# A change to a kernel

A Trainium2 kernel in raw Bass. Each change is traced through the code before it is run; then its result is given, and at the end why.

## The inputs

From the reference program:

~~~python
D_MODEL = 1024
BATCH = 1
SEQ = 512
DEPTH = 2
DEC_BATCH = 8
DEC_SEQ = 4
PAST_LEN = 1024
PAGE_SIZE = 128
N_RET_LAYERS = DEPTH // 2
N_ATTN_LAYERS = DEPTH - N_RET_LAYERS
RET_HEADS = 4
RET_DK = D_MODEL // RET_HEADS
RET_DV = 2 * D_MODEL // RET_HEADS
RET_CHUNK = 128
N_HEADS = 16
N_KV_HEADS = 4
HEAD_DIM = 64
GROUP = N_HEADS // N_KV_HEADS
WINDOW = 128
D_FF = ((8 * D_MODEL // 3 + 255) // 256) * 256
ROPE_THETA = 10000.0
EPS = 1e-6
NEG_INF = -1e30
kernel_name = "yoco_retention_swa_sink_decoder_step"
_drawn_inputs = setup_inputs
def setup_inputs(seed: int = 0) -> dict:
    key = jax.random.key(seed)
    ks = jax.random.split(key, 20)
    f32 = jnp.float32
    res = (2.0 * DEPTH) ** -0.5
    w_cache = min(WINDOW, PAST_LEN)
    nrm = lambda k, shape, s: jax.random.normal(k, shape, f32) * s
    return {
        "x_prompt": nrm(ks[0], (BATCH, SEQ, D_MODEL), 1.0),
        "x_sample": nrm(ks[1], (DEC_BATCH, DEC_SEQ, D_MODEL), 1.0),
        "state_ret": nrm(ks[2], (N_RET_LAYERS, DEC_BATCH, RET_HEADS, RET_DK, RET_DV), 0.1),
        "cache_k": nrm(ks[3], (DEC_BATCH, w_cache, N_KV_HEADS, HEAD_DIM), 1.0),
        "cache_v": nrm(ks[4], (DEC_BATCH, w_cache, N_KV_HEADS, HEAD_DIM), 1.0),
        "ln_ret": 1.0 + nrm(ks[5], (N_RET_LAYERS, D_MODEL), 0.02),
        "w_ret_in": nrm(ks[6], (N_RET_LAYERS, D_MODEL, 2 * RET_HEADS * RET_DK + 2 * RET_HEADS * RET_DV), D_MODEL ** -0.5),
        "w_ret_out": nrm(ks[7], (N_RET_LAYERS, RET_HEADS * RET_DV, D_MODEL), res * (RET_HEADS * RET_DV) ** -0.5),
        "ln_ffn": 1.0 + nrm(ks[8], (DEPTH, D_MODEL), 0.02),
        "w_ffn_in": nrm(ks[9], (DEPTH, D_MODEL, 2 * D_FF), D_MODEL ** -0.5),
        "w_ffn_out": nrm(ks[10], (DEPTH, D_FF, D_MODEL), res * D_FF ** -0.5),
        "ln_kv": 1.0 + nrm(ks[11], (D_MODEL,), 0.02),
        "w_kv": nrm(ks[12], (D_MODEL, 2 * N_KV_HEADS * HEAD_DIM), D_MODEL ** -0.5),
        "k_norm": 1.0 + nrm(ks[13], (HEAD_DIM,), 0.02),
        "ln_attn": 1.0 + nrm(ks[14], (N_ATTN_LAYERS, D_MODEL), 0.02),
        "w_q": nrm(ks[15], (N_ATTN_LAYERS, D_MODEL, N_HEADS * HEAD_DIM), D_MODEL ** -0.5),
        "q_norm": 1.0 + nrm(ks[16], (N_ATTN_LAYERS, HEAD_DIM), 0.02),
        "sinks": nrm(ks[17], (N_ATTN_LAYERS, N_HEADS), 0.5),
        "w_o": nrm(ks[18], (N_ATTN_LAYERS, N_HEADS * HEAD_DIM, D_MODEL), res * (N_HEADS * HEAD_DIM) ** -0.5),
    }
def setup_inputs(seed=0):
    import zlib
    import numpy as np
    out = dict(_drawn_inputs(seed))
    spreads = {}
    factors = {'ln_ffn': 5.123,
     'ln_kv': 7.949,
     'k_norm': 7.92,
     'ln_attn': 31.042,
     'q_norm': 26.661,
     'sinks': 200.0}
    for name, (base, spread) in spreads.items():
        noise = np.random.default_rng([zlib.crc32(name.encode()), seed]).standard_normal(out[name].shape)
        drawn = base * np.exp(spread * noise) if base else spread * noise
        out[name] = jnp.asarray(drawn.astype(out[name].dtype))
    for name, factor in factors.items():
        out[name] = (out[name] * factor).astype(out[name].dtype)
    return out
~~~

## The kernel

This version passes the check below. Parts that the changes do not touch are left out, as marked.

~~~python
from contextlib import ExitStack
import numpy as np
import concourse.bass as bass
from concourse import mybir
F32 = mybir.dt.float32
F32R = mybir.dt.float32r
ACT = mybir.ActivationFunctionType
ALU = mybir.AluOpType
AX = mybir.AxisListType
P = 128
D = 1024
KT = D // P
B, TD = 8, 4
NS_TOK = B * TD
SEQ = 512
NCH = SEQ // P
T = NS_TOK + SEQ
HT = T // 2
RH, DK, DV = 4, 256, 512
FF = 2816
NH, NKV, HD = 16, 4, 64
# ... lines 22 to 26 left out
RET_BLOCKS = 16
RET_FIRST = 4
N_FFN0 = RH * RET_BLOCKS
FFN_BLOCKS = sum(2 * p + KT for p in ROUNDS)
N_ATT = N_FFN0 + FFN_BLOCKS
# ... lines 32 to 34 left out
C_REP4 = 512
# ... lines 36 to 39 left out
C_EPS = C_BMASK + 8
C_SEL = C_EPS + 1
C_TS = C_SEL + 4 * 32
C_MASK = C_TS + 4 * 32
NC_FIX = C_MASK + 256
G_RET, G_FFN0, G_FFN1, G_KV, G_ATT, G_KN, G_QN = 0, 8, 16, 24, 32, 40, 41
G_SINK = 42
G_SINKS = G_SINK + NH
NG = G_SINKS + NKV
# ... lines 49 to 59 left out
A_QT, A_KTT, A_VT, A_COSA, A_SINA = 0, 4352, 5440, 6720, 7264
A_KCT, A_VCACHE, A_NRM, A_SMASK = 7808, 9856, 11904, 14080
A_KC = (11904, 12928)
A_S, A_PT = (11904, 12960), 6720
A_PS, A_PPT = (7808, 8832, 11904), (12960, 9856)
# ... lines 65 to 67 left out
S_AT = ((1, 0), (4, 0), (5, 0), (4, 384))
# ... lines 69 to 76 left out
class Index:
    def __init__(self, c, *terms):
        self.c, self.terms = c, terms
    def __add__(self, n):
        return Index(self.c + n, *self.terms)
    def loop(self, stride, i):
        return Index(self.c, *self.terms, (stride, i))
    def half(self):
        return Index(self.c // 2, *[(s // 2, i) for s, i in self.terms])
    def times(self, m):
        return Index(self.c * m, *[(s * m, i) for s, i in self.terms])
    @property
    def v(self):
        out = self.c
        for s, i in self.terms:
            out = i * s + out
        return out
class Chain:
    def __init__(self, eng, sem):
        self.eng, self.sem, self.at = eng, sem, Index(0)
        self.k = 0
    def link(self, ins):
        ins.then_inc(self.sem, 1)
        self.k += 1
        self.eng.wait_ge(self.sem, (self.at + self.k).v)
# ... lines 102 to 110 left out
BIAS = 4
OUT_BIAS = 2
def build(nc, A):
    with ExitStack() as ctx:
        sb = lambda n, s, d=F32: ctx.enter_context(nc.sbuf_tensor(n, s, d))
        sem = lambda n: ctx.enter_context(nc.semaphore(n))
        x = sb("x", [P, KT, T])
        xg_hi, xg_lo = sb("xg_hi", [P, KT, T], F32R), sb("xg_lo", [P, KT, T], F32R)
        pr_hi, pr_lo = sb("pr_hi", [P, KT, T], F32R), sb("pr_lo", [P, KT, T], F32R)
        w_raw = sb("w_raw", [P, 2, BLK])
        w_hi, w_lo = sb("w_hi", [P, 4, BLK], F32R), sb("w_lo", [P, 4, BLK], F32R)
        rstd, sqsum, sq = sb("rstd", [P, T]), sb("sqsum", [P, T]), sb("sq", [P, T])
        rstd_tok = sb("rstd_tok", [P, 8])
        cst, gain = sb("cst", [P, NC_FIX]), sb("gain", [P, NG])
        arena = sb("arena", [P, ARENA])
        s_hi, s_lo = sb("s_hi", [P, 2, DV], F32R), sb("s_lo", [P, 2, DV], F32R)
        v_stack = sb("v_stack", [P, DV], F32R)
# ... lines 128 to 133 stand in the diff
        w_hi_done, w_lo_done, blocks = sem("w_hi_done"), sem("w_lo_done"), sem("blocks")
        gain_in, cst_in, table_in = sem("gain_in"), sem("cst_in"), sem("table_in")
        xg_hi_done, xg_lo_done = sem("xg_hi_done"), sem("xg_lo_done")
        pg_hi_done, pg_lo_done = sem("pg_hi_done"), sem("pg_lo_done")
        x_done, sumsq_done = sem("x_done"), sem("sumsq_done")
        stat_mm, stat_sqrt, rstd_done = sem("stat_mm"), sem("stat_sqrt"), sem("rstd_done")
        gp_chain, v_chain, a_chain = sem("gp_chain"), sem("v_chain"), sem("a_chain")
        x_in, x_squared, dec_in = [sem(f"x_in{k}") for k in range(KT // 2)], sem("x_squared"), sem("dec_in")
        v_sum, v_evac, v_centred = sem("v_sum"), sem("v_evac"), sem("v_centred")
        qk_evac, gate_evac, out_evac = sem("qk_evac"), sem("gate_evac"), sem("out_evac")
        krep_done, ktr_done, scores_done = sem("krep_done"), sem("ktr_done"), sem("scores_done")
        ktok_done, masked_done, pstate_mm, pstate_evac = sem("ktok_done"), sem("masked_done"), sem("pstate_mm"), sem("pstate_evac")
        inner_done, o_evac = sem("inner_done"), sem("o_evac")
        khi_done, kmask_done, vrep_mm, vhi_done, vlo_done = sem("khi_done"), sem("kmask_done"), sem("vrep_mm"), sem("vhi_done"), sem("vlo_done")
        qhi_done, qlo_done, qm_zero = sem("qhi_done"), sem("qlo_done"), sem("qm_zero")
        s_in, s_hi_done, s_lo_done = [sem(f"s_in{s}") for s in range(S_SLOTS)], sem("s_hi_done"), sem("s_lo_done")
        pst_out = sem("pst_out")
        state_read, upd_done, s_new, s_out = sem("state_read"), sem("upd_done"), sem("s_new"), [sem(f"s_out{s}") for s in range(S_SLOTS)]
        cross_evac, so_done, gate_pre, gate_act, gate_kept = sem("cross_evac"), sem("so_done"), sem("gate_pre"), sem("gate_act"), sem("gate_kept")
        so_centred, so_sqrt, so_normed, so_turned = sem("so_centred"), sem("so_sqrt"), sem("so_normed"), sem("so_turned")
        so_mixed, so_hi, so_lo = sem("so_mixed"), sem("so_hi"), sem("so_lo")
        osq_done, osqsum_done = sem("osq_done"), sem("osqsum_done")
        var_mm, var_sqrt, mixed, mixed_hi, mixed_lo = sem("var_mm"), sem("var_sqrt"), sem("mixed"), sem("mixed_hi"), sem("mixed_lo")
# ... lines 157 to 162 stand in the diff
        kout_mm, kout_done, copies, y_out, caches_out = sem("kout_mm"), sem("kout_done"), sem("copies"), sem("y_out"), sem("caches_out")
        def ar(off, *shape):
            n = int(np.prod(shape))
            v = arena[:, off:off + n]
            if len(shape) == 2:
                v = v.rearrange("p (a b) -> p a b", a=shape[0])
            if len(shape) == 3:
                v = v.rearrange("p (a b c) -> p a b c", a=shape[0], b=shape[1])
            return v
        two = lambda ap: ap.rearrange("p (s t) -> p s t", s=2)
        pair = lambda c: ps[:, 2 * c:2 * c + 2, 0:HT]
        ident, ones, ones64, rot = (cst[:, o:o + P] for o in (C_IDENT, C_ONES, C_ONES64, C_ROT))
        eps = cst[:, C_EPS:C_EPS + 1]
        g_col = lambda o, k: gain[:, o + k:o + k + 1]
        tok = lambda t: slice(0, P) if t == 0 else slice(NS_TOK + P * (t - 1), NS_TOK + P * t)
# ... lines 178 to 180 left out
        v_cen = ar(A_VC, NCH, DV)
        k_tok = ar(A_KTOK, NCH, DK)
# ... lines 183 to 185 left out
        pst = ar(A_TMP, 2, DV)
        cross = arena[0:64, A_CROSS:A_CROSS + DV]
        so_tok = arena[0:32, A_CROSS:A_CROSS + DV]
        tmp = ar(A_TMP, 2, T)
        osum = ar(A_TMP, 2, SEQ)
        dec = arena[:, A_DEC:A_DEC + SEQ]
        sel_h = arena[0:64, A_SEL:A_SEL + 32]
        gate_s, o_s = ar(A_GATE_S, 4, NS_TOK), ar(A_O_S, 4, NS_TOK)
        v_sums = small[:, 0:8]
        so_sum, so_var = small[0:32, 8:9], small[0:32, 9:10]
        k_rep = ar(A_TMP, 2, P)
        k_st = arena[:, A_TMP + 256:A_TMP + 512]
# ... lines 198 to 203 stand in the diff
            def weights(n):
                if n.terms or n.c >= 2:
                    sp.wait_ge(w_lo_done, (n + (-1)).v)
                src = A["w"][bass.ds(n.v, 1)].rearrange("a p n -> (a p) n") if n.terms else A["w"][n.c]
                sp.dma_start(w_raw[:, n.c % 2, :], src).then_inc(w_in[n.c % 2], 16)
            def state(one, h, b):
                if one.terms or one.c or b >= S_SLOTS:
                    sp.wait_ge(s_out[b % S_SLOTS], (one.times(B // S_SLOTS) + b // S_SLOTS).times(16).v)
                src = A["state"][b][bass.ds(h, 1)].rearrange("a (t p) e -> (a p) t e", p=P)
                sp.dma_start(s_buf[:, b % S_SLOTS, :, :], src).then_inc(s_in[b % S_SLOTS], 16)
            def head(one, h, last_head):
                n = one.times(RET_BLOCKS) + RET_FIRST
# ... lines 216 to 239 left out
            n0 = N_FFN0 + 2
# ... lines 241 to 243 left out
        def split_hi(act, n):
            act.wait_ge(w_in[n.c % 2], (n.half() + 1).times(16).v)
            act.wait_ge(blocks, (n + 1).v)
# ... lines 247 to 251 left out
        def product(pe, bank_pair, w_of, n_k, mov, tail=None, halves=(0, 1)):
            hi, lo = mov
            for k in range(n_k):
                if tail is not None:
                    tail(k)
                for w, xs in ((0, (hi, lo)), (1, (hi,))):
                    for xi, xm in enumerate(xs):
                        for s in halves:
                            last = pe.matmul(ps[:, 2 * bank_pair + s, 0:HT], w_of(w, k), xm[:, k, s * HT:(s + 1) * HT],
                                             start=(k == 0 and w == 0 and xi == 0), stop=(k == n_k - 1 and w == 1))
            return last
        def w_tile(n):
            return lambda w, k: (w_hi, w_lo)[w][:, n.c % 4, k * P:(k + 1) * P]
# ... lines 265 to 273 left out
        def stats_mm(pe, r, tok_major):
            pe.wait_ge(sumsq_done, r + 1)
# ... lines 276 to 281 left out
        def stats_act(act, r, tok_major):
# ... lines 283 to 285 left out
            if tok_major:
                nc.scalar.activation(rstd_tok[:, 0:5], ps[:, 6, 300:305], ACT.Sqrt, bias=eps, scale=1.0 / D).then_inc(stat_sqrt, 1)
            else:
                act.sem_inc(stat_sqrt, 1)
            nc.scalar.activation(two(rstd[:, :]), pair(3), ACT.Sqrt, bias=eps, scale=1.0 / D).then_inc(stat_sqrt, 1)
        def stats_dve(dve, r, tok_major):
            dve.wait_ge(stat_sqrt, 2 * r + 2)
            if tok_major:
                nc.vector.reciprocal(rstd_tok[:, 0:5], rstd_tok[:, 0:5]).then_inc(rstd_done, 1)
            else:
                dve.sem_inc(rstd_done, 1)
            nc.vector.reciprocal(rstd[:, :], rstd[:, :]).then_inc(rstd_done, 1)
            dve.wait_ge(rstd_done, 2 * r + 2)
        @block.gpsimd
        def _(gp):
            gp.wait_ge(x_in[2], 16)
            gp.dma_start(cst[:, :], A["cst"]).then_inc(cst_in, 16)
            gp.dma_start(arena[:, A_COS:A_COS + 2 * T], A["rope_ret"]).then_inc(table_in, 16)
            gp.dma_start(dec, A["dec"][0]).then_inc(dec_in, 16)
            nc.gpsimd.memset(q_masked.bitcast(F32), 0.0).then_inc(qm_zero, 1)
            count = [0]
            def sumsq(r, k, ready, val):
                gp.wait_ge(ready, val)
                if k == 0:
                    if r:
                        gp.wait_ge(stat_mm, r)
                    last = nc.gpsimd.tensor_tensor(sqsum[:, :], x[:, k, :], x[:, k, :], ALU.mult)
                else:
                    nc.gpsimd.tensor_tensor(sq[:, :], x[:, k, :], x[:, k, :], ALU.mult).then_inc(gp_chain, 1)
                    count[0] += 1
                    gp.wait_ge(gp_chain, count[0])
                    last = nc.gpsimd.tensor_tensor(sqsum[:, :], sqsum[:, :], sq[:, :], ALU.add)
                if k == KT - 1:
                    last.then_inc(sumsq_done, 1)
                else:
                    last.then_inc(gp_chain, 1)
                    count[0] += 1
                    gp.wait_ge(gp_chain, count[0])
            for h in range(RH):
                if h + 1 < RH:
                    gp.wait_ge(masked_done, h + 1)
                    gp.dma_start(dec, A["dec"][h + 1]).then_inc(dec_in, 16)
                gp.wait_ge(pstate_evac, h + 1)
                gp.dma_start(A["st_p"][0, h].rearrange("(t p) e -> p t e", p=P), pst).then_inc(pst_out, 16)
                for b in range(B):
                    gp.wait_ge(s_new, B * h + b + 1)
                    gp.dma_start(A["st_s"][b, h].rearrange("(t p) e -> p t e", p=P), s_buf[:, b % S_SLOTS, :, :])\
                        .then_inc(s_out[b % S_SLOTS], 16)
                if h == 0:
                    for name, out in (("cache_k", "ck_s"), ("cache_v", "cv_s")):
                        gp.dma_start(A[out][:, 0:WIN - TD, :], A[name][:, TD:WIN, :]).then_inc(copies, 16)
            for k in range(KT):
                sumsq(1, k, out_evac, 4 * (RH - 1) + OUT_BIAS + k // 2 + 1)
            gp.wait_ge(so_lo, RH)
            gp.wait_ge(pst_out, 16 * RH)
            for s in range(S_SLOTS):
                gp.wait_ge(s_out[s], 16 * RH * B // S_SLOTS)
            gp.dma_start(arena[:, A_COSA:A_COSA + 2 * T], A["rope_att"]).then_inc(table_in, 16)
            gp.dma_start(arena[:, A_SMASK:A_SMASK + 1056], A["smask"]).then_inc(table_in, 16)
            gp.dma_start(ar(A_VCACHE, B, 256), A["cache_v"].rearrange("b w f -> w b f")).then_inc(kc_in, 16)
            for half in range(2):
                gp.dma_start(ar(A_KC[half], 4, 256), A["cache_k"][4 * half:4 * half + 4].rearrange("b w f -> w b f")).then_inc(kc_in, 16)
            for k in range(KT):
# ... lines 349 to 355 stand in the diff
            v_att = ar(A_VT, 5, 256)
            gp.dma_start(A["cv_p"], v_att[:, 4, :]).then_inc(caches_out, 16)
            for b in range(B):
                gp.dma_start(A["cv_s"][b, WIN - TD:WIN, :], v_att[TD * b:TD * b + TD, 0, :]).then_inc(caches_out, 16)
            gp.wait_ge(kout_done, 2)
            k_out = sqsum[:, 0:512].rearrange("p (a b) -> p a b", a=2)
            gp.dma_start(A["ck_p"], k_out[:, 0, :]).then_inc(caches_out, 16)
            for b in range(B):
                gp.dma_start(A["ck_s"][b, WIN - TD:WIN, :], k_out[TD * b:TD * b + TD, 1, :]).then_inc(caches_out, 16)
            gp.wait_ge(caches_out, 16 * (2 + 2 * B))
            for k in range(KT):
                sumsq(3, k, x_done, KT + k + 1)
            for k in range(KT):
                gp.wait_ge(x_done, 2 * KT + k + 1)
                gp.dma_start(A["y"][:, k, :], x[:, k, :]).then_inc(y_out, 16)
            gp.wait_ge(y_out, 16 * KT)
            gp.wait_ge(copies, 32)
            gp.wait_ge(pst_out, 16 * RH)
            for s in range(S_SLOTS):
                gp.wait_ge(s_out[s], 16 * RH * B // S_SLOTS)
        @block.scalar
        def _(act):
            ch = Chain(act, a_chain)
            def gained_hi(k, off, dst, done):
                nc.scalar.activation(dst[:, k, :], x[:, k, :], ACT.Copy, scale=g_col(off, k)).then_inc(done, 1)
            act.dma_start(gain[:, :], A["gain"]).then_inc(gain_in, 16)
# ... lines 382 to 385 left out
            for k in range(KT):
                act.wait_ge(x_in[k // 2], 16)
                gained_hi(k, G_RET, xg_hi, xg_hi_done)
                nc.scalar.activation(ar(A_Q, KT, T)[:, k, :], x[:, k, :], ACT.Square).then_inc(x_squared, 1)
# ... lines 390 to 393 left out
            def qk(h, n, tail):
# ... lines 395 to 399 left out
                for d in range(2):
                    qv = q_masked[:, d * QMW:(d + 1) * QMW].rearrange("p (b c) -> p b c", c=132)
                    last = nc.scalar.activation(qv[:, :, 0:TD], q_t[:, d, 0:NS_TOK].rearrange("p (b t) -> p b t", t=TD), ACT.Copy)
                last.then_inc(qhi_done, 1)
                for d in range(2):
                    last = nc.scalar.activation(k_rep[:, d, :].rearrange("p (r t) -> p r t", r=4),
                                                k_t[:, d, 0:NS_TOK].unsqueeze(1).broadcast_to([P, 4, NS_TOK]), ACT.Copy)
                last.then_inc(krep_done, 1)
            def head(one, last_head):
# ... lines 409 to 414 left out
                for t in range(5):
                    if t < 4:
                        act.wait_ge(v_sum, (one.times(4) + (t + 1)).v)
                    else:
                        act.wait_ge(blocks, (n + (4 + BIAS)).v)
# ... lines 420 to 436 left out
                act.sem_inc(o_evac, 1)
                nc.scalar.activation(osq, o_t, ACT.Square).then_inc(osq_done, 1)
                for g in range(4):
                    state_hi(2 * g + 1)
                    if g == 1:
                        act.wait_ge(var_mm, (one + 1).v)
                        nc.scalar.activation(osum[:, 0, :], ps[:, VAR_BANK, :], ACT.Sqrt, bias=eps, scale=1.0 / DV).then_inc(var_sqrt, 1)
# ... lines 444 to 450 left out
                nc.scalar.activation(gate_s, gate_t[:, :, 0:NS_TOK], ACT.Copy).then_inc(gate_kept, 1)
# ... lines 452 to 454 left out
                def tail(c):
                    if c == 0:
                        act.wait_ge(mixed, (one + 1).v)
                        nc.scalar.activation(pr_hi[:, 0:4, NS_TOK:T], o_t, ACT.Copy).then_inc(mixed_hi, 1)
                    if c == 1:
                        act.wait_ge(so_centred, (one + 1).v)
                        ch.link(nc.scalar.activation(ps[0:32, SO_BANK, :], so_tok, ACT.Square, accum_out=so_var))
                        nc.scalar.activation(so_var, so_var, ACT.Sqrt, bias=eps[0:32, :], scale=1.0 / DV).then_inc(so_sqrt, 1)
                    if c == 2:
                        act.wait_ge(so_mixed, (one + 1).v)
                        nc.scalar.activation(pr_hi[:, 0:4, 0:NS_TOK], o_s, ACT.Copy).then_inc(so_hi, 1)
# ... lines 466 to 520 left out
            ffn(N_FFN0, 1, 0)
            act.wait_ge(blocks, N_ATT + BIAS)
            for k in range(KT):
                gained_hi(k, G_ATT, pr_hi, pg_hi_done)
            for c in range(2):
                split_hi(act, Index(N_ATT + 2 + c))
# ... lines 527 to 531 left out
            for c in range(2, 4):
                split_hi(act, Index(N_ATT + 2 + c))
            nrm, kt, qt = ar(A_NRM, 4, T), ar(A_KTT, 2, T), ar(A_QT, KT, T)
            tile = lambda i: kt[:, i, :] if i < 2 else qt[:, i - 2, :]
            def squares(i):
                act.wait_ge(q_raw, i + 1)
                if i >= 2:
                    act.wait_ge(nrm_mm, i - 1)
                else:
                    act.wait_ge(kct_mm, 2)
                nc.scalar.activation(nrm[:, 2 + i % 2, :], tile(i), ACT.Square).then_inc(nrm_sq, 1)
            def norm_sqrt(i):
                act.wait_ge(nrm_mm, i + 1)
# ... lines 545 to 564 stand in the diff
            st_ = small
            def exps_s(g):
                S = ar(A_S[g % 2], 1056)
                act.wait_ge(att_max, g + 1)
                neg = st_[:, 52 + g % 2:53 + g % 2]
                nc.scalar.activation(st_[:, 56 + g % 2:57 + g % 2], gain[:, G_SINKS + g:G_SINKS + g + 1], ACT.Exp, bias=neg)
                nc.scalar.activation(S, S, ACT.Exp, bias=neg, accum_out=st_[:, 54 + g % 2:55 + g % 2]).then_inc(att_exp, 1)
            exps_s(0)
            exps_s(1)
            for g in range(NKV):
                u, lo_p = g // 2, 64 * (g % 2)
                act.wait_ge(att_tr, g + 1)
                if g:
# ... lines 578 to 580 left out
                if g + 2 < NKV:
                    exps_s(g + 2)
                act.wait_ge(att_pv, g + 1)
                nc.scalar.activation(xg_hi[lo_p:lo_p + 64, 4 * u:4 * u + 4, 0:NS_TOK],
                                     ps[lo_p:lo_p + 64, 6 + g % 2, 0:P].rearrange("p (j t) -> p j t", j=4), ACT.Copy).then_inc(att_hi, 1)
            def exps(n):
                c, g = units[n]
                w0 = P if c == 0 else 0
                e = 4 * (n % 4)
                S = ar(A_PS[n % 3], 4, 256)
                act.wait_ge(att_max, NKV + n + 1)
                for j in range(4):
                    nc.scalar.activation(st_[:, 32 + e + j:33 + e + j], gain[:, G_SINK + 4 * g + j:G_SINK + 4 * g + j + 1], ACT.Exp,
                                         bias=st_[:, e + j:e + j + 1])
                for j in range(4):
                    last = nc.scalar.activation(S[:, j, w0:256], S[:, j, w0:256], ACT.Exp, bias=st_[:, e + j:e + j + 1],
                                                accum_out=st_[:, 16 + e + j:17 + e + j])
                last.then_inc(att_exp, 1)
            def probs_t(n):
                k0 = 1 if units[n][0] == 0 else 0
                act.wait_ge(att_tr, NKV + n + 1)
                if n >= 2:
                    act.wait_ge(att_pv, NKV + n - 1)
                nc.scalar.activation(ar(A_PPT[n % 2], 2, 512)[:, k0:2, :], ps[:, 4 + k0:6, :], ACT.Copy).then_inc(att_pt, 1)
            def outs(n):
                c, g = units[n]
                u, lo_p = g // 2, 64 * (g % 2)
                act.wait_ge(att_pv, NKV + n + 1)
                nc.scalar.activation(xg_hi[lo_p:lo_p + 64, 4 * u:4 * u + 4, tok(c + 1)],
# ... lines 610 to 623 left out
        def _(pe):
            pe.sem_inc(blocks, BIAS)
            pe.sem_inc(state_read, 1)
            xg, pr = (xg_hi, xg_lo), (pr_hi, pr_lo)
            def qk(h, n, before, beside):
                for c in range(4):
# ... lines 630 to 633 left out
                    product(pe, QK_PAIRS[c], w_tile(Index(c)), KT, xg, lambda k: beside(c, k)).then_inc(blocks, 1)
            def head(one, last_head):
# ... lines 636 to 638 left out
                for kb in range(4):
# ... lines 640 to 647 left out
                    last.then_inc(blocks, 1)
# ... lines 649 to 656 left out
                    if kb == 1:
                        pe.wait_ge(ktok_done, (one + 1).v)
                        for J in range(NCH):
                            bank, col = S_AT[J]
# ... lines 661 to 667 left out
                pe.matmul(ps[:, VREP_BANK, :], cst[0:32, C_REP4:C_REP4 + P], v_tok(0)[0:32, :], start=True, stop=True).then_inc(vrep_mm, 1)
# ... lines 669 to 752 left out
                for g in range(4):
# ... lines 754 to 758 left out
                    out_tiles(g, (0,) if last_head and g < 2 else (0, 1)).then_inc(blocks, 1)
# ... lines 760 to 769 left out
            def gemm(n, pos, n_k, mov, tail=None):
                pe.wait_ge(w_lo_done, (n + 1).v)
                pe.wait_ge(evac, (n + (1 - N_FFN0)).v)
                product(pe, pos, w_tile(n), n_k, mov, tail).then_inc(blocks, 1)
            def ffn(n0, r_stats, layer):
                mov, hid = (xg, pr) if layer == 0 else (pr, xg)
                pairs = sum(ROUNDS) * layer
                for r, np_ in enumerate(ROUNDS):
                    first = 1 if r == 0 else 0
                    if first:
                        for c in range(4):
# ... lines 781 to 783 left out
                            if c == 2:
                                pe.wait_ge(evac, n0 - N_FFN0 + BIAS)
# ... lines 786 to 801 left out
            ffn(N_FFN0, 1, 0)
            for c in range(2):
# ... lines 804 to 806 left out
                gemm(Index(N_ATT + c), c, KT, xg, tail)
                if c == 0:
                    pe.wait_ge(evac, N_ATT - N_FFN0 + BIAS - 1)
# ... lines 810 to 817 left out
            pe.wait_ge(evac, N_ATT - N_FFN0 + BIAS)
            stats_mm(pe, 2, True)
            pe.wait_ge(kct_done, 2)
            pe.wait_ge(w_lo_done, N_ATT + 4)
            for t in range(5):
                if t == 4:
                    pe.wait_ge(stat_sqrt, 6)
                last = token_product(pe, 4 + t // 2, (t % 2) * 256, t, (2, 3), 4, 256, xg, 0, KT)
            last.then_inc(blocks, 2)
            nrm, kt, qt, v_att = ar(A_NRM, 4, T), ar(A_KTT, 2, T), ar(A_QT, KT, T), ar(A_VT, 5, 256)
            tile = lambda i: kt[:, i, :] if i < 2 else qt[:, i - 2, :]
            def head_sums(i):
                pe.wait_ge(nrm_sq, i + 1)
                if i:
                    pe.wait_ge(nrm_sqrt, i)
                for s in range(2):
                    last = pe.matmul(ps[:, 4 + s, 0:HT], ones64, nrm[:, 2 + i % 2, s * HT:(s + 1) * HT], start=True, stop=True)
                last.then_inc(nrm_mm, 1)
            def rotate(i):
                pe.wait_ge(nrm_y, i + 1)
                if i:
                    pe.wait_ge(rope_done, i)
# ... lines 840 to 845 stand in the diff
                if j == 0:
# ... lines 847 to 860 stand in the diff
                pe.transpose(ps[:, 3, u * P:u * P + P], kt[:, u, tok(4)], ident)
            for u in range(2):
                last = pe.transpose(ps[0:32, 4, u * P:u * P + P], kt[:, u, 0:NS_TOK], ident)
            last.then_inc(kout_mm, 1)
            kct, vc = ar(A_KCT, 2, B * P), ar(A_VCACHE, B, 256)
            qs_keep = sq[:, 0:256].rearrange("p (u c) -> p u c", u=2)
            pe.wait_ge(qsr_done, 1)
            def scores_s(g):
                u, rows = g // 2, slice(64 * (g % 2), 64 * (g % 2) + 64)
                if g:
                    pe.wait_ge(att_masked, g)
                for i in range(2):
                    pe.matmul(ps[:, i, :], qs_keep[rows, u, :], kct[rows, u, i * 512:i * 512 + 512], start=True, stop=True)
                pe.matmul(ps[:, 2, 0:32], qs_keep[rows, u, :], kt[rows, u, 0:NS_TOK], start=True, stop=True).then_inc(att_s, 1)
            scores_s(0)
            scores_s(1)
            for g in range(NKV):
# ... lines 878 to 883 left out
                S = ar(A_S[g % 2], 1056)
                for i in range(B):
                    pe.transpose(ps[:, 3 + i // 4, (i % 4) * P:(i % 4) * P + P], S[:, i * P:i * P + P], ident)
                pe.transpose(ps[0:32, 5, 0:P], S[:, 1024:1056], ident).then_inc(att_tr, 1)
                if g + 2 < NKV:
# ... lines 889 to 893 left out
                for i in range(B):
                    pe.matmul(ps[rows, 6 + g % 2, 0:P], vc[:, i, g * HD:g * HD + HD], pt[:, i, :], start=(i == 0), stop=False)
                pe.matmul(ps[rows, 6 + g % 2, 0:P], v_att[0:32, 0, g * HD:g * HD + HD], pt_new[:, :], start=False, stop=True).then_inc(att_pv, 1)
            def scores(n):
                c, g = units[n]
                u, rows = g // 2, slice(64 * (g % 2), 64 * (g % 2) + 64)
                w0 = P if c == 0 else 0
                pe.wait_ge(att_masked, NKV + max(n - 1, 0))
                for j in range(4):
                    last = pe.matmul(ps[:, 2 * (n % 2) + j // 2, (j % 2) * 256 + w0:(j % 2) * 256 + 256], qt[rows, 4 * u + j, tok(c + 1)],
                                     kt[rows, u, NS_TOK + P * (c - 1) + w0:NS_TOK + P * (c + 1)], start=True, stop=True)
                last.then_inc(att_s, 1)
            def turned(n):
                k0 = 1 if units[n][0] == 0 else 0
                S = ar(A_PS[n % 3], 4, 256)
                pe.wait_ge(att_p, NKV + n + 1)
                pe.wait_ge(att_pt, NKV + n)
# ... lines 911 to 914 left out
            def values(n):
# ... lines 916 to 918 left out
                pe.wait_ge(att_pt, NKV + n + 1)
                pe.wait_ge(att_lo, NKV + n - 1)
# ... lines 921 to 931 left out
            pe.wait_ge(att_lo, NKV + len(units))
# ... lines 933 to 936 left out
        def _(dve):
            V = nc.vector
            ch = Chain(dve, v_chain)
            tt = lambda out, a, b, op: V.tensor_tensor(out, a, b, op)
            dve.sem_inc(evac, BIAS)
            dve.sem_inc(out_evac, OUT_BIAS)
            def gained_lo(k, off, hi, lo, hi_done, at, done):
                dve.wait_ge(hi_done, at)
                V.scalar_tensor_tensor(out=lo[:, k, :], in0=x[:, k, :], scalar=g_col(off, k), in1=hi[:, k, :].bitcast(F32),
                                       op0=ALU.mult, op1=ALU.subtract).then_inc(done, 1)
# ... lines 947 to 955 left out
            tt(sqsum[:, :], xsq[:, 0, :], xsq[:, 1, :], ALU.add).then_inc(sumsq_done, 1)
            cos_r, sin_r = ar(A_COS, T), ar(A_SIN_T, T)
            def qk(h, n, tail):
                for c in range(4):
# ... lines 960 to 964 left out
                    dve.wait_ge(blocks, (n + (c + 1 + BIAS)).v)
# ... lines 966 to 983 left out
            def head(one, h, last_head):
# ... lines 985 to 1001 left out
                for J in range(NCH):
                    bank, col = S_AT[J]
# ... lines 1004 to 1103 left out
            def ffn(n0, r_stats, layer):
                out_hi, out_lo = (pr_hi, pr_lo) if layer == 0 else (xg_hi, xg_lo)
                pairs = sum(ROUNDS) * layer
                for r, np_ in enumerate(ROUNDS):
                    def turn(n, q, m):
                        for p2 in range(2):
# ... lines 1110 to 1114 left out
                            dve.wait_ge(blocks, (n + (2 * p2 + 1 + BIAS)).v)
                            tt(two(a_t), pair(2 * p2), two(rstd[:, :]), ALU.mult).then_inc(ta_done, 1)
                            dve.wait_ge(ta_done, (q + p2 + 1).v)
                            dve.sem_inc(evac, 1)
                            dve.wait_ge(blocks, (n + (2 * p2 + 2 + BIAS)).v)
                            tt(two(b_t), pair(2 * p2 + 1), two(rstd[:, :]), ALU.mult).then_inc(evac, 1)
                            dve.wait_ge(evac, (n + (2 * p2 + 2 + BIAS - N_FFN0)).v)
                            dve.wait_ge(silu_done, (q + p2 + 1).v)
                            tt(b_t, b_t, a_t, ALU.mult).then_inc(hid_done, 1)
# ... lines 1124 to 1133 left out
                    if r < 2:
                        with dve.Fori(0, 2) as i:
                            for c in range(4):
                                split_lo(dve, Index(n0 + 2 + c).loop(4, i))
                                dve.wait_ge(blocks, Index(n0 + c + 1 + BIAS).loop(4, i).v)
                                xm = x[:, bass.ds(i * 4 + c, 1), :].rearrange("p a (s t) -> p (a s) t", s=2)
                                tt(xm, xm, pair(c), ALU.add).then_inc(evac, 1)
# ... lines 1141 to 1148 left out
            def x_add(n, m, at):
                dve.wait_ge(blocks, n + 1 + BIAS)
                tt(two(x[:, m, :]), two(x[:, m, :]), pair(m % 4), ALU.add).then_inc(x_done, 1)
                dve.wait_ge(x_done, at + 1)
                dve.sem_inc(evac, 1)
            ffn(N_FFN0, 1, 0)
            for k in range(KT):
                gained_lo(k, G_ATT, pr_hi, pr_lo, pg_hi_done, k + 1, pg_lo_done)
            for c in range(2):
                split_lo(dve, Index(N_ATT + 2 + c))
            stats_dve(dve, 2, True)
            nrm, kt, qt, v_att = ar(A_NRM, 4, T), ar(A_KTT, 2, T), ar(A_QT, KT, T), ar(A_VT, 5, 256)
            cos_a, sin_a = ar(A_COSA, T), ar(A_SINA, T)
            tile = lambda i: kt[:, i, :] if i < 2 else qt[:, i - 2, :]
            def raw(i, n, pos):
                dve.wait_ge(blocks, n + 1 + BIAS)
                tt(two(tile(i)), pair(pos), two(rstd[:, :]), ALU.mult).then_inc(evac, 1)
                dve.wait_ge(evac, n - N_FFN0 + 1 + BIAS)
                dve.sem_inc(q_raw, 1)
            def normed(i):
                dve.wait_ge(nrm_sqrt, i + 1)
                ch.link(V.reciprocal(nrm[:, i % 2, :], nrm[:, i % 2, :]))
                gk = gain[:, G_KN:G_KN + 1] if i < 2 else gain[:, G_QN:G_QN + 1]
                V.scalar_tensor_tensor(out=tile(i), in0=tile(i), scalar=gk, in1=nrm[:, i % 2, :], op0=ALU.mult, op1=ALU.mult).then_inc(nrm_y, 1)
            def roped(i):
                dve.wait_ge(rot_mm, i + 1)
                t0 = nrm[:, i % 2, :]
                ch.link(tt(two(t0), pair(3), two(sin_a), ALU.mult))
                dve.wait_ge(cos_done, i + 1)
                tt(tile(i), tile(i), t0, ALU.add).then_inc(rope_done, 1)
                dve.wait_ge(rope_done, i + 1)
            raw(0, N_ATT, 0)
            raw(1, N_ATT + 1, 1)
            for c in range(2, 4):
                split_lo(dve, Index(N_ATT + 2 + c))
            dve.wait_ge(blocks, N_ATT + 4 + BIAS)
            for t in range(5):
                last = V.tensor_scalar(v_att[:, t, :], ps[:, 4 + t // 2, (t % 2) * 256:(t % 2) * 256 + 256], rstd_tok[:, t:t + 1], None, ALU.mult)
            last.then_inc(va_done, 1)
# ... lines 1188 to 1211 stand in the diff
                ch.link(tt(mx, mx, gain[:, G_SINKS + g:G_SINKS + g + 1], ALU.max))
                V.tensor_scalar(st_[:, 52 + g % 2:53 + g % 2], mx, -1.0, None, ALU.mult).then_inc(att_max, 1)
            maxima_s(0)
            maxima_s(1)
            for g in range(NKV):
                u, lo_p = g // 2, 64 * (g % 2)
                S, den = ar(A_S[g % 2], 1056), st_[:, 54 + g % 2:55 + g % 2]
                dve.wait_ge(att_exp, g + 1)
                ch.link(tt(den, den, st_[:, 56 + g % 2:57 + g % 2], ALU.add))
                ch.link(V.reciprocal(den, den))
                V.tensor_scalar(S, S, den, None, ALU.mult).then_inc(att_p, 1)
                if g + 2 < NKV:
                    maxima_s(g + 2)
                dve.wait_ge(att_hi, g + 1)
                tt(xg_lo[lo_p:lo_p + 64, 4 * u:4 * u + 4, 0:NS_TOK], ps[lo_p:lo_p + 64, 6 + g % 2, 0:P].rearrange("p (j t) -> p j t", j=4),
                   xg_hi[lo_p:lo_p + 64, 4 * u:4 * u + 4, 0:NS_TOK].bitcast(F32), ALU.subtract).then_inc(att_lo, 1)
            def maxima(n):
                c, g = units[n]
                w0 = P if c == 0 else 0
                e = 4 * (n % 4)
# ... lines 1232 to 1240 stand in the diff
                V.tensor_scalar(st_[:, e:e + 4], mx, -1.0, None, ALU.mult).then_inc(att_max, 1)
            def probs(n):
                w0 = P if units[n][0] == 0 else 0
                e = 4 * (n % 4)
                S, den = ar(A_PS[n % 3], 4, 256), st_[:, 16 + e:20 + e]
                dve.wait_ge(att_exp, NKV + n + 1)
                ch.link(tt(den, den, st_[:, 32 + e:36 + e], ALU.add))
                ch.link(V.reciprocal(den, den))
                tt(S[:, :, w0:256], S[:, :, w0:256], den.unsqueeze(2).broadcast_to([P, 4, 256 - w0]), ALU.mult).then_inc(att_p, 1)
            def att_rest(n):
                c, g = units[n]
                u, lo_p = g // 2, 64 * (g % 2)
                dve.wait_ge(att_hi, NKV + n + 1)
                tt(xg_lo[lo_p:lo_p + 64, 4 * u:4 * u + 4, tok(c + 1)], ps[lo_p:lo_p + 64, 6 + n % 2, :].rearrange("p (j t) -> p j t", j=4),
                   xg_hi[lo_p:lo_p + 64, 4 * u:4 * u + 4, tok(c + 1)].bitcast(F32), ALU.subtract).then_inc(att_lo, 1)
# ... lines 1256 to 1263 left out
            for m in range(KT):
                split_lo(dve, Index(N_ATT + 12 + 2 + m))
                x_add(N_ATT + 12 + m, m, KT + m)
                gained_lo(m, G_FFN1, pr_hi, pr_lo, pg_hi_done, KT + m + 1, pg_lo_done)
            ffn(N_FFN1, 3, 1)
def _tables():
# ... lines 1270 to 1286 left out
    c[0:32, C_REP4:C_REP4 + P] = (p[0:32, None] == p[None, :] % 32)
    for h in range(RH):
        for J in range(NCH):
# ... lines 1290 to 1367 left out
        np.repeat(sink.reshape(NKV, GROUP).T, NS_TOK, axis=0),
# ... lines 1369 to 1383 left out
~~~

## The check

Each version is built for the chip and then run in the instruction-level simulator with its race detector on. The run must end, and the outputs must be finite and agree with the reference within bounds. A version can fail by a data race, a semaphore race, a deadlock, NaN or inf, wrong values, a read of memory that it has not written, or a refusal by the build. The simulator fills memory that was never written with NaN and refuses most reads of bytes that still belong to an earlier tile. The race detector takes semaphore waits and drains, with what follows from them, as order. Queue order serves between TensorE's matmuls and transposes, except in the row-tile case below; on another engine it does not order a compute instruction's write after an earlier compute instruction's read, whatever the distance. It also counts as data races, when nothing orders them, two engines on one PSUM bank and 32-partition quadrant, reads included; two matmuls from different row tiles of one tiling mode into one bank and quadrant; and two Pool instructions in which different Q7 cores both read or both write the same 16 partitions, the cores being counted from each operand's start partition. A wait on an engine's compute instruction covers its earlier compute instructions. Most reads of SBUF or PSUM bytes last written under another tensor's name are refused, padding included.

## Change 1, to the kernel above

~~~diff
--- before.py
+++ after.py
@@ -128,6 +128,7 @@
         k_stack = sb("k_stack", [P, DK], F32R)
         k_masked = pr_hi[:, 4:8, :].rearrange("p k t -> p (k t)")[:, 0:B * DK].rearrange("p (b d) -> p b d", b=B)
         q_masked = pr_lo[:, 4:8, :].rearrange("p k t -> p (k t)")[:, 0:2 * QMW]
+        q_fac = sb("q_fac", [P, 80])
         small, pt_new = sb("small", [P, 64]), sb("pt_new", [32, P])
         ps = ctx.enter_context(nc.psum_tensor("ps", [P, 8, 512], F32))
         w_in = [sem("w_in0"), sem("w_in1")]
@@ -157,6 +158,7 @@
         evac = sem("evac")
         ta_done, silu_done, hid_done, hid_hi, hid_lo = sem("ta_done"), sem("silu_done"), sem("hid_done"), sem("hid_hi"), sem("hid_lo")
         nrm_sq, nrm_mm, nrm_sqrt, nrm_y, rot_mm, rope_done = sem("nrm_sq"), sem("nrm_mm"), sem("nrm_sqrt"), sem("nrm_y"), sem("rot_mm"), sem("rope_done")
+        q_sq, q_sums, q_means, q_root, kv_raw = sem("q_sq"), sem("q_sums"), sem("q_means"), sem("q_root"), sem("kv_raw")
         q_raw, va_done, kc_in, kct_mm, kct_done, qsr_done = sem("q_raw"), sem("va_done"), sem("kc_in"), sem("kct_mm"), sem("kct_done"), sem("qsr_done")
         att_s, att_max, att_exp, att_p, att_tr, att_pt, att_pv = sem("att_s"), sem("att_max"), sem("att_exp"), sem("att_p"), sem("att_tr"), sem("att_pt"), sem("att_pv")
         cos_done, att_hi, att_lo, att_masked = sem("cos_done"), sem("att_hi"), sem("att_lo"), sem("att_masked")
@@ -198,6 +200,12 @@
         ofs_st = (0, 512, 896, 1152)
         st = lambda J: arena[:, A_ST + ofs_st[J]:A_ST + ofs_st[J] + SEQ - P * J]
         units = [(c, g) for c in range(NCH) for g in range(NKV)]
+        ROT_MID = {2: 0, 3: 2, 4: 4, 5: 6, 6: 7, 7: 8}
+        ROT_END = {2: 1, 3: 3, 4: 5}
+        QS_BANK, QS_COL = 4, 300
+        NQ = 2 * KT * NCH
+        rstd_s = q_fac[:, 72:73]
+        q_sq_s = sq[:, 256:512].rearrange("p (u c) -> p u c", u=2)
         block = ctx.enter_context(nc.Block())
         @block.sync
         def _(sp):
@@ -349,7 +357,6 @@
                 sumsq(2, k, x_done, k + 1)
             kt, qt = ar(A_KTT, 2, T), ar(A_QT, KT, T)
             for i in range(10):
-                gp.wait_ge(nrm_y, i + 1)
                 gp.wait_ge(rot_mm, i + 1)
                 tile = kt[:, i, :] if i < 2 else qt[:, i - 2, :]
                 nc.gpsimd.tensor_tensor(tile, tile, arena[:, A_COSA:A_COSA + T], ALU.mult).then_inc(cos_done, 1)
@@ -545,20 +552,30 @@
                 if i >= 2:
                     act.wait_ge(rope_done, i - 1)
                 nc.scalar.activation(two(nrm[:, i % 2, :]), pair(2), ACT.Sqrt, bias=eps, scale=1.0 / HD).then_inc(nrm_sqrt, 1)
+            def q_squares(j):
+                act.wait_ge(blocks, N_ATT + 4 + j + 1 + BIAS)
+                if j >= 2:
+                    act.wait_ge(q_sums, j - 1)
+                else:
+                    act.wait_ge(nrm_mm, j + 1)
+                nc.scalar.activation(q_sq_s[:, j // 4, (j % 4) * NS_TOK:(j % 4 + 1) * NS_TOK], ps[:, 2 * (j % 2), 0:NS_TOK], ACT.Square)
+                nc.scalar.activation(two(nrm[:, 2 + j % 2, :]), pair(j % 2), ACT.Square).then_inc(q_sq, 1)
             squares(0)
             squares(1)
             for j in range(KT):
                 split_hi(act, Index(N_ATT + 4 + 2 + j))
-                norm_sqrt(j)
-                squares(j + 2)
-            norm_sqrt(8)
-            norm_sqrt(9)
+                if j < 2:
+                    norm_sqrt(j)
+                if j == 0:
+                    act.wait_ge(sumsq_done, 3)
+                q_squares(j)
+            act.wait_ge(q_means, 1)
+            nc.scalar.activation(q_fac[:, 0:NQ + NKV], q_fac[:, 0:NQ + NKV], ACT.Sqrt, bias=eps, scale=1.0 / HD).then_inc(q_root, 1)
             k_out = sqsum[:, 0:512].rearrange("p (a b) -> p a b", a=2)
             act.wait_ge(kout_mm, 1)
             nc.scalar.activation(k_out[:, 0, :], ps[:, 3, 0:256], ACT.Copy).then_inc(kout_done, 1)
             nc.scalar.activation(k_out[0:32, 1, :], ps[0:32, 4, 0:256], ACT.Copy).then_inc(kout_done, 1)
             qs_keep = sq[:, 0:256].rearrange("p (u c) -> p u c", u=2)
-            act.wait_ge(sumsq_done, 3)
             for u in range(2):
                 last = nc.scalar.activation(qs_keep[:, u, :].rearrange("p (j t) -> p j t", j=4), qt[:, 4 * u:4 * u + 4, 0:NS_TOK], ACT.Copy)
             last.then_inc(qsr_done, 1)
@@ -840,6 +857,17 @@
                 for s in range(2):
                     last = pe.matmul(ps[:, 6 + s, 0:HT], rot, tile(i)[:, s * HT:(s + 1) * HT], start=True, stop=True)
                 last.then_inc(rot_mm, 1)
+            def q_square_sums(j):
+                pe.wait_ge(q_sq, j + 1)
+                for c in range(NCH):
+                    col = QS_COL + 2 * (c * KT + j)
+                    last = pe.matmul(ps[:, QS_BANK, col:col + 2], nrm[:, 2 + j % 2, tok(c + 1)], ones64[:, 63:65], start=True, stop=True)
+                last.then_inc(q_sums, 1)
+            def beside_q(j, k):
+                if k == 2 and j:
+                    q_square_sums(j - 1)
+                if k == KT // 2 and j in ROT_MID:
+                    rotate(ROT_MID[j])
             pe.wait_ge(va_done, 1)
             for j in range(KT):
                 n = N_ATT + 4 + j
@@ -847,14 +875,18 @@
                     pe.wait_ge(pg_lo_done, KT)
                 pe.wait_ge(w_lo_done, n + 1)
                 pe.wait_ge(evac, n - 2 + BIAS - N_FFN0 + 1)
-                product(pe, j % 2, w_tile(Index(n)), KT, pr).then_inc(blocks, 1)
-                head_sums(j)
-                if j:
-                    rotate(j - 1)
-            head_sums(8)
-            rotate(7)
-            head_sums(9)
-            rotate(8)
+                if j >= 2:
+                    pe.wait_ge(q_sq, j - 1)
+                product(pe, j % 2, w_tile(Index(n)), KT, pr, lambda k: beside_q(j, k)).then_inc(blocks, 1)
+                if j < 2:
+                    head_sums(j)
+                if j in ROT_END:
+                    rotate(ROT_END[j])
+            q_square_sums(KT - 1)
+            for u in range(2):
+                pe.matmul(ps[:, QS_BANK, QS_COL + NQ + 2 * u:QS_COL + NQ + 2 * u + 2], q_sq_s[:, u, :], ones64[:, 63:65], start=True, stop=True)
+            pe.matmul(ps[:, QS_BANK, QS_COL + NQ + NKV:QS_COL + NQ + NKV + 1], cst[0:32, C_REP4:C_REP4 + P], rstd_tok[0:32, 0:1],
+                      start=True, stop=True).then_inc(q_sums, 1)
             rotate(9)
             pe.wait_ge(rope_done, 10)
             for u in range(2):
@@ -1188,24 +1220,46 @@
             dve.wait_ge(va_done, 1)
             dve.sem_inc(evac, 2)
             dve.wait_ge(table_in, 48)
+            def raw_q(j):
+                n = N_ATT + 4 + j
+                dve.wait_ge(blocks, n + 1 + BIAS)
+                V.tensor_scalar(two(qt[:, j, :]), pair(j % 2), gain[:, G_QN:G_QN + 1], None, ALU.mult).then_inc(evac, 1)
+                dve.wait_ge(evac, n - N_FFN0 + 1 + BIAS)
+                dve.sem_inc(nrm_y, 1)
             for j in range(KT):
                 split_lo(dve, Index(N_ATT + 4 + 2 + j))
-                raw(2 + j, N_ATT + 4 + j, j % 2)
-                normed(j)
-                if j:
-                    roped(j - 1)
-            normed(8)
-            roped(7)
-            normed(9)
-            roped(8)
+                if j in ROT_MID:
+                    roped(ROT_MID[j])
+                raw_q(j)
+                if j < 2:
+                    normed(j)
+                if j in ROT_END:
+                    roped(ROT_END[j])
+            ch.link(tt(q_fac[:, 74:79], rstd_tok[:, 0:5], rstd_tok[:, 0:5], ALU.mult))
+            dve.wait_ge(q_sums, KT + 1)
+            V.tensor_copy(rstd_s, ps[:, QS_BANK, QS_COL + NQ + NKV:QS_COL + NQ + NKV + 1])
+            for c in range(NCH):
+                V.tensor_scalar(q_fac[:, 2 * KT * c:2 * KT * (c + 1)], ps[:, QS_BANK, QS_COL + 2 * KT * c:QS_COL + 2 * KT * (c + 1)],
+                                q_fac[:, 75 + c:76 + c], None, ALU.mult)
+            ch.link(V.tensor_copy(q_fac[:, NQ:NQ + NKV], ps[:, QS_BANK, QS_COL + NQ:QS_COL + NQ + NKV]))
+            ch.link(V.tensor_scalar(q_fac[:, NQ:NQ + NKV], q_fac[:, NQ:NQ + NKV], rstd_s, None, ALU.mult))
+            V.tensor_scalar(q_fac[:, NQ:NQ + NKV], q_fac[:, NQ:NQ + NKV], rstd_s, None, ALU.mult).then_inc(q_means, 1)
             roped(9)
+            ch.link(V.tensor_scalar(q_fac[:, 74:79], rstd_tok[:, 0:5], HD ** -0.5, None, ALU.mult))
+            ch.link(V.tensor_scalar(rstd_s, rstd_s, HD ** -0.5, None, ALU.mult))
+            dve.wait_ge(q_root, 1)
+            ch.link(V.reciprocal(q_fac[:, 0:NQ + NKV], q_fac[:, 0:NQ + NKV]))
+            for c in range(NCH):
+                V.tensor_scalar(q_fac[:, 2 * KT * c:2 * KT * (c + 1)], q_fac[:, 2 * KT * c:2 * KT * (c + 1)], q_fac[:, 75 + c:76 + c], None, ALU.mult)
+            ch.link(V.tensor_scalar(q_fac[:, NQ:NQ + NKV], q_fac[:, NQ:NQ + NKV], rstd_s, None, ALU.mult))
             st_, smask = small, ar(A_SMASK, 1056)
             def maxima_s(g):
                 S, mx = ar(A_S[g % 2], 1056), st_[:, 58:59]
                 dve.wait_ge(att_s, g + 1)
                 if g >= 2:
                     dve.wait_ge(att_tr, g - 1)
-                V.scalar_tensor_tensor(out=S, in0=ps[:, 0:3, :].rearrange("p b c -> p (b c)")[:, 0:1056], scalar=HD ** -0.5, in1=smask,
+                V.scalar_tensor_tensor(out=S, in0=ps[:, 0:3, :].rearrange("p b c -> p (b c)")[:, 0:1056],
+                                       scalar=q_fac[:, NQ + g:NQ + g + 1], in1=smask,
                                        op0=ALU.mult, op1=ALU.add).then_inc(att_masked, 1)
                 dve.wait_ge(att_masked, g + 1)
                 ch.link(V.tensor_reduce(mx, S, AX.X, ALU.max))
@@ -1232,9 +1286,12 @@
                 S, mx = ar(A_PS[n % 3], 4, 256), st_[:, 48:52]
                 dve.wait_ge(att_s, NKV + n + 1)
                 dve.wait_ge(att_tr, NKV + max(n - 2, 0))
-                mask = cst[:, C_MASK + w0:C_MASK + 256].unsqueeze(1).broadcast_to([P, 4, 256 - w0])
                 src = ps[:, 2 * (n % 2):2 * (n % 2) + 2, :].rearrange("p b (j c) -> p (b j) c", j=2)[:, :, w0:256]
-                V.scalar_tensor_tensor(out=S[:, :, w0:256], in0=src, scalar=HD ** -0.5, in1=mask, op0=ALU.mult, op1=ALU.add).then_inc(att_masked, 1)
+                for j in range(4):
+                    f = 2 * KT * c + 2 * (4 * (g // 2) + j) + g % 2
+                    last = V.scalar_tensor_tensor(out=S[:, j, w0:256], in0=src[:, j, :], scalar=q_fac[:, f:f + 1], in1=cst[:, C_MASK + w0:C_MASK + 256],
+                                                  op0=ALU.mult, op1=ALU.add)
+                last.then_inc(att_masked, 1)
                 dve.wait_ge(att_masked, NKV + n + 1)
                 ch.link(V.tensor_reduce(mx, S[:, :, w0:256], AX.X, ALU.max))
                 ch.link(tt(mx, mx, gain[:, G_SINK + 4 * g:G_SINK + 4 * g + 4], ALU.max))
~~~

### Trace

**Step 1. Hunks in order.**
- New SBUF `q_fac` [P,80] F32 (320 bytes per partition), five semaphores (`kv_raw` has no printed use).
- Names: `ROT_MID`, `ROT_END`, `QS_BANK`=4, `QS_COL`=300, `NQ`=64, `rstd_s`=`q_fac` column 72, `q_sq_s`=`sq` columns 256:512.
- Pool: `gp.wait_ge(nrm_y, i + 1)` is removed from the cosine loop.
- ACT: `squares`/`norm_sqrt` for the eight q tiles become `q_squares(j)`, reading `pair(j % 2)` in PSUM into `nrm[:, 2 + j % 2]` and `q_sq_s`; a Sqrt on `q_fac`; the `sumsq_done` wait moves earlier.
- PE: `q_square_sums`, `beside_q`, new rotation placement, sums into bank 4 columns 300 to 368.
- DVE: `raw_q` multiplies PSUM by the q gain only; factors are built in `q_fac`; the mask-and-scale steps use `q_fac` as pointer scalars.

**Step 2. Algebra and indices.** Old: q·rstd·gain/sqrt(mean(q²rstd²)+eps), then HD^-0.5 at the scores. New: q·gain in `qt`, with rstd·HD^-0.5/sqrt(sum·rstd²/HD+eps) on the query's row. Rotation is linear, so the factor commutes. `ones64[:, 63:65]` takes one column of each 64-row block, giving both heads of a tile. The column is 2*(c*8+j)+half; the reader uses f = 16c + 2*(4*(g//2)+j) + g%2, the same index. For samples, `C_REP4` gives row m the value rstd[m % 32], which matches the (j t) order of `qs_keep`. Prompt chunk c uses `rstd_tok` column c+1, stored at 75+c. The values agree.

**Step 3. Bank 4 sharing.** `head_sums` writes columns 0:272; the new sums occupy 300:369, inside 512. `start=True` clears written-bits of the bank, but no group is open across it: `head_sums` starts and stops in each matmul, and product groups lie in banks 0 to 3. Does PE write bank 4 while ACT reads it in `norm_sqrt`? `q_square_sums(0)` waits `q_sq` 1, which follows `norm_sqrt(0)` on ACT; sum 1 waits `q_sq` 2, after `norm_sqrt(1)`. DVE reads bank 4 after `q_sums` 9 (8+1). The later transposes into bank 4 wait `rope_done` 10, which follows those DVE reads. Ordered.

**Step 4. Progress of the pipeline.** Is there a cycle? In product 3, `q_square_sums(2)` needs `q_sq` 3, whose waits are product 2 and `q_sums` 1; `rotate(2)` needs `rope_done` 2, from `roped(1)`, which DVE does at the end of trip 2 after `rotate(1)` at the end of PE trip 2. At the end of trip 3 `rotate(3)` needs `roped(2)`, which needs only `rotate(2)`. The last trip: `rotate(8)` in product 7 needs `rope_done` 8 from `roped(7)` in DVE trip 6, whose rotation is in product 6. `nrm_y` must be 9, and `raw_q(6)` brings it to 7+2=9. `rotate(9)` needs 10, from `raw_q(7)`, and `rope_done` 9. No cycle appears in the printed waits.

**Step 5. Who reads the q product's banks?** ACT:
`act.wait_ge(blocks, N_ATT + 4 + j + 1 + BIAS)`, then Square of `ps[:, 2 * (j % 2), 0:NS_TOK]` and of `pair(j % 2)`.
DVE: `dve.wait_ge(blocks, n + 1 + BIAS)` with n = N_ATT+4+j, then `V.tensor_scalar(two(qt[:, j, :]), pair(j % 2), ...)`.
Both wait for the same value of `blocks`, and both read the same two banks over all 128 partitions. Previously `squares` read the SBUF tile after `q_raw`. Is there an indirect order now?

For j=0, ACT also waits `nrm_mm` 1, incremented by `head_sums(0)`, which PE issues right after product 0. Its waits are `nrm_sq` 1 only, an ACT signal. `norm_sqrt(0)` and `sumsq_done` 3 come from PE and Pool work that does not include `raw_q(0)`. DVE's `raw_q(0)` has before it only `split_lo`, which depends on ACT's `split_hi`, earlier than the squares. Neither read waits for the other.

For j=2 (banks 0 and 1 again), ACT adds `q_sums` 1, issued in product 1. DVE's `roped(0)` waits `rot_mm` 1 from mid-product 2 and `cos_done` 1 from Pool. Neither path carries `q_sq` 3 or the `evac` of `raw_q(2)`. For j=7, ACT waits `q_sums` 6 and DVE has already done `roped(8)`; again only product 7 is common.

The PE waits `evac` and `q_sq` for product j+2 protect the reads against the next write, not against each other.

**Step 6. What that overlap is.** The Trainium skill's PSUM page states that two engines on one bank and quadrant at once collide, ScalarE read with VectorE read included, with wrong data for the readers. The check counts it too. The pair is unordered on every trip, so the finding is a bank conflict.

**Step 7. The meaning of `nrm_y`.** DVE increments in the order `raw_q(0)` 1, `normed(0)` 2, `raw_q(1)` 3, `normed(1)` 4. `rotate(0)` waits for 1, met before `normed(0)` has written `kt[:, 0]`. Does anything else order it? `rotate(0)` is in product 2, which waits `evac` through `raw_q(0)`, `w_lo_done` through the split before `raw_q(0)`, and `q_sq` 1; `q_square_sums(1)` adds `q_sq` 2, reached on ACT without `normed(0)` in any printed wait. ACT's left-out lines in `split_hi` cannot be judged. On the printed lines, PE may read `kt[:, 0]` unordered with DVE's write: a second race. The Pool's `rot_mm` wait inherits that hole for tile 0. Tile 1 is safe, because `rotate(1)` waits `rope_done` 1 and `roped(0)` follows `normed(1)`.

**Step 8. Remaining places.** `q_sq_s` overwrites half of `sq`; Pool's use ends at `sumsq_done` 3, awaited first. `nrm[:, 2 + j % 2]` is reused after `q_sums` j-1. In the factor code, the link after the `NQ` copy covers the unlinked copy of `rstd_s`; columns 74:79 are rewritten only after linked readers; Sqrt waits `q_means`, and the reciprocal waits `q_root`. All 68 columns are written before ACT reads them. Each DVE instruction has one PSUM tensor, and pointer scalars are [P,1] F32 in SBUF; these are legal.

**Step 9. Weighing.** The values, the space and the progress hold. The earliest certain fault is the unordered pair in step 5, ACT's Square and DVE's `tensor_scalar` on `pair(0)` at j=0, repeated for every j. The `rotate(0)` hole is the same class. The forecast is a data race reported as a PSUM bank conflict.

Verdict before the run: it fails with a data race (chance of passing: 4 in 100).

### Result

The version failed with a data race.

~~~text
PsumBankConflict: PSUM bank conflict (core 0): Activation READ(ps) and the earlier DVE READ(ps) both use PSUM bank 0, partitions 0-31, and nothing orders them: the earlier instruction is DVE instruction #609 and engine Activation is only synchronized with DVE instructions through #607.
Prior Instruction I-9492 : DVE TensorScalarPtr wait:S[blocks]>=141 out=[dt.float32@arena_set:[[15168, 128], [1, 544]]] in=[dt.float32@ps_set:[[4096, 128], [512, 2], [1, 272]], dt.float32@gain_set+41:[[62, 128], [1, 1]]] op0=AluOpType.mult reverse0=False op1=AluOpType.bypass reverse1=False apply_transpose=False is_tensor_scalar_addr=False is_scalar_tensor_tensor=False is_tensor_tensor_scan=False negate_second_output=False  update:S[evac]++1
Current Instruction I-1365 : ACT Activation wait:S[nrm_mm]>=1 out=[dt.float32@sq_set+256:[[544, 128], [1, 32]]] in=[dt.float32@ps_set:[[4096, 128], [1, 32]], 0, 1, 0] func=ActivationFunctionType.Square 
~~~

## Trying a fix

Steps 5 and 6 found it: DVE #609 is `raw_q(0)` reading `pair(0)` under `blocks` 141, and ACT's Square reads bank 0 under `nrm_mm` 1. ACT must wait for `evac`. Step 7's hole is mended too: `rotate(0)` and `rotate(1)` need `nrm_y` 2 and 4.

~~~diff
--- before.py
+++ after.py
@@ -555,4 +555,5 @@
             def q_squares(j):
                 act.wait_ge(blocks, N_ATT + 4 + j + 1 + BIAS)
+                act.wait_ge(evac, N_ATT + 4 + j - N_FFN0 + 1 + BIAS)
                 if j >= 2:
                     act.wait_ge(q_sums, j - 1)
@@ -852,5 +853,5 @@
                 last.then_inc(nrm_mm, 1)
             def rotate(i):
-                pe.wait_ge(nrm_y, i + 1)
+                pe.wait_ge(nrm_y, 2 * (i + 1) if i < 2 else i + 1)
                 if i:
                     pe.wait_ge(rope_done, i)
~~~

ACT now squares product j only after `raw_q(j)` has read it; the `evac` count is the one DVE itself awaits. No cycle arises: `raw_q(j)` needs only product j, earlier rotations and the `split_hi` that ACT issues before `q_squares(j)`. The `nrm_y` counts 2 and 4 come in DVE trips 0 and 1, before product 2 needs them. The risk left is a later fault in the factor code or the score scaling, which this stop hid. Chance of passing: 85 in 100.

The patched version passed the check.

The run confirms that the patched version is ordered as the check demands; it was not run on a chip. The patch cures the fault; ACT's Square no longer overlaps DVE's read of that product. "`rotate(0)` and `rotate(1)` need `nrm_y` 2 and 4" is false for `rotate(1)`: `rope_done` 1 already follows `normed(1)`. The list that begins "needs only product j" is incomplete: `roped` also waits `cos_done`, and `normed` waits `nrm_sqrt`. No cycle comes of either: Pool gives `cos_done` after the same rotations, and ACT runs `norm_sqrt(j)` before `q_squares(j)`. Beside the first hunk, `rotate(0)` does not need the count 2 either: `q_square_sums(1)` stands before it in product 2 and waits `q_sq` 2, and `q_squares(1)` now waits for the `evac` of `raw_q(1)`, which follows `normed(0)` on DVE. On the printed lines the `rotate` hunk is therefore redundant in the patched version. Neither hunk was tested alone.

## Why change 1 failed

The deciding rule stands in the check and in the Trainium skill's PSUM page: two engines on one bank and quadrant conflict, reads included, unless something orders them. By that page a chip is harmed when the reads overlap: a collision error, and readers mostly get wrong data.

Before the change ACT squared the SBUF tile after `q_raw`, so it did not read the product's banks there.

The trace in hindsight. The forecast was right. Step 5 decided it, with the pair, bank and trip that the message names. Its claim for the other trips was not run.

Step 4 is false in "which needs only `rotate(2)`": `roped(2)` also waits `cos_done` 3. The conclusion about progress stands, and the passing run supports it for the patched version.

Step 8 is false in "overwrites half of `sq`": `q_sq_s` takes 256 of 544 columns. "Pool's use ends at `sumsq_done` 3" is false too: `sumsq(3, ...)` writes `sq` again later, behind `x_done`; only round 2 ends there. It is also false in "Each DVE instruction has one PSUM tensor": the scalings of `q_fac` in place have none.

Step 7's second race, `rotate(0)` passing on `nrm_y` 1 from `raw_q(0)`, holds on the printed lines; the message does not show it, and the trace left `split_hi`'s hidden lines open. The patched version lacks it: `rotate(0)` waits for 2, which `normed(0)` supplies. The pass also settles values and space for that version.

To carry over. When an engine's input is moved from an SBUF copy back to the PSUM bank that another engine is evacuating, check, where the two share a quadrant, that waits, direct or through other engines, put one read after the other and not only after the matmul. When one semaphore takes increments from two kinds of step, recount which step each wait is met by.
